# A change to a kernel

A Trainium2 kernel in Tile. Each change is traced through the code before it is run; then its result is given, and at the end why.

## The inputs

From the reference program:

~~~python
D_MODEL = 1024
BATCH = 1
SEQ = 1024
DEPTH = 1
DEC_BATCH = 8
DEC_SEQ = 4
PAST_LEN = 256
PAGE_SIZE = 128
R_HEADS = 8
R_HD = 64
R_WIDTH = R_HEADS * R_HD
LORA_W = 64
LORA_A = 64
SHIFT_COLS = 3 * R_WIDTH + LORA_W + LORA_A
GN_EPS = 64e-5
A_GROUPS = ((128, 1), (512, 4), (2048, 16))
N_GROUPS = 3
A_HEADS = 4
A_HD = 128
A_QKV_W = N_GROUPS * A_HEADS * A_HD
A_WIDTH = A_HEADS * A_HD
N_IN = SHIFT_COLS + R_WIDTH + 3 * A_QKV_W + A_WIDTH + 2 * D_MODEL
ALPHA = (2 * DEPTH) ** 0.25
BETA = (8 * DEPTH) ** -0.25
LN_EPS = 1e-5
NEG = -1e30
kernel_name = "rwkv7_dilated_attn_hybrid_step"
F32 = jnp.float32
_drawn_inputs = setup_inputs
def setup_inputs(seed: int = 0) -> dict:
    key = jax.random.key(seed)
    ks = jax.random.split(key, 32)
    n = lambda i, shape: jax.random.normal(ks[i], shape, F32)
    L = DEPTH
    col_scale = np.ones((N_IN,), np.float32)
    col_scale[2 * R_WIDTH:3 * R_WIDTH] = BETA
    v0 = SHIFT_COLS + R_WIDTH + 2 * A_QKV_W
    col_scale[v0:v0 + A_QKV_W] = BETA
    wb = [min(w, PAST_LEN) for (w, _) in A_GROUPS]
    return {
        "x_prompt": n(0, (BATCH, SEQ, D_MODEL)),
        "x_sample": n(1, (DEC_BATCH, DEC_SEQ, D_MODEL)),
        "cache_kv_g1": n(2, (L, DEC_BATCH, wb[0], 2, A_HEADS, A_HD)),
        "cache_kv_g2": n(3, (L, DEC_BATCH, wb[1], 2, A_HEADS, A_HD)),
        "cache_kv_g3": n(4, (L, DEC_BATCH, wb[2], 2, A_HEADS, A_HD)),
        "state_rwkv_wkv": 0.5 * n(5, (L, DEC_BATCH, R_HEADS, R_HD, R_HD)),
        "state_rwkv_shift": n(6, (L, DEC_BATCH, SHIFT_COLS)),
        "w_in": n(7, (L, D_MODEL, N_IN)) * (D_MODEL ** -0.5) * jnp.asarray(col_scale),
        "b_gate": 0.1 * n(8, (L, 2 * D_MODEL)),
        "mu_shift": jax.random.uniform(ks[9], (L, SHIFT_COLS), F32),
        "w0": jax.random.uniform(ks[10], (L, R_WIDTH), F32, -3.0, 1.0),
        "w_w2": n(11, (L, LORA_W, R_WIDTH)) * (LORA_W ** -0.5),
        "a0": 0.5 * n(12, (L, R_WIDTH)),
        "w_a2": n(13, (L, LORA_A, R_WIDTH)) * (LORA_A ** -0.5),
        "k_k": 0.85 + 0.05 * n(14, (L, R_WIDTH)),
        "k_a": 1.0 + 0.05 * n(15, (L, R_WIDTH)),
        "r_k": 0.1 * n(16, (L, R_HEADS, R_HD)),
        "lnx_g": 1.0 + 0.05 * n(17, (L, R_WIDTH)),
        "lnx_b": 0.02 * n(18, (L, R_WIDTH)),
        "w_oa": n(19, (L, R_WIDTH, D_MODEL)) * (R_WIDTH ** -0.5),
        "w_ob": n(20, (L, A_WIDTH, D_MODEL)) * (A_WIDTH ** -0.5),
        "w_out": n(21, (L, D_MODEL, D_MODEL)) * (D_MODEL ** -0.5) * BETA,
        "ln_g": 1.0 + 0.05 * n(22, (L, D_MODEL)),
        "ln_b": 0.02 * n(23, (L, D_MODEL)),
    }
def setup_inputs(seed=0):
    import zlib
    import numpy as np
    out = dict(_drawn_inputs(seed))
    spreads = {}
    factors = {'cache_kv_g1': 4.056,
     'cache_kv_g2': 6.054,
     'cache_kv_g3': 8.0,
     'b_gate': 8.0,
     'k_k': 13.905,
     'lnx_g': 7.474,
     'lnx_b': 28.673,
     'w_ob': 3.139,
     'ln_b': 2.913,
     'r_k': 3.765}
    for name, (base, spread) in spreads.items():
        noise = np.random.default_rng([zlib.crc32(name.encode()), seed]).standard_normal(out[name].shape)
        drawn = base * np.exp(spread * noise) if base else spread * noise
        out[name] = __import__('jax').numpy.asarray(drawn.astype(out[name].dtype))
    for name, factor in factors.items():
        out[name] = (out[name] * factor).astype(out[name].dtype)
    return out
~~~

## The kernel

This version passes the check below. Parts that the changes do not touch are left out, as marked.

~~~python
import itertools
import math
from contextlib import ExitStack
import numpy as np
import concourse.bass as bass
import concourse.tile as tile
from concourse import mybir
from concourse._compat import with_exitstack
F32 = mybir.dt.float32
F32R = mybir.dt.float32r
I32 = mybir.dt.int32
AF = mybir.ActivationFunctionType
ALU = mybir.AluOpType
AX = mybir.AxisListType
P = 128
D = 1024
KT = D // P
SEQ = 1024
NB = 8
NT = 4
NS = NB * NT
TOK = SEQ + NS
CH = TOK // 3
NCOL = 9344
PJ = 4
PIECE = 3
D_PN, D_KR, D_AT, D_G, D_W, D_INV, D_UP = 0.65, 1.81, 4.5, 0.2, 2.09, 1.3, 8.4
D_PM, D_HOP, D_ST, D_GN, D_IN, D_U0, D_MASK = 0.9, 1.25, 1.75, 12.6, 11.0, 1.2, 1.2
SMALL = 1.0
RS = 8
CDEC = math.exp(-0.5)
ALPHA = 2.0 ** 0.25
SCALE = 1.0 / math.sqrt(128.0)
NEG = -1e30
GN_EPS = 64e-5
LN_EPS = 1e-5
Q0, K0, V0 = 2176, 3712, 5248
ZA0, GR0, GA0 = 6784, 7296, 8320
def _constants():
    r = np.arange(P)
    ident = np.eye(P, dtype=np.float32)
    bones = (r[:, None] // 64 == r[None, :] // 64).astype(np.float32)
    cm = []
    for p in range(2):
        j, i = r[:, None] % 64, r[None, :] % 64
        kap = (r[None, :] // 64) == (1 - p)
        cm.append(np.where(kap, j < i, j <= i).astype(np.float32))
    rmask = np.ones((P, 512), np.float32)
    rmask[:, ::64] = 0.0
    i, j = r[:, None], r[None, :]
    prev = np.where(j >= i, 0.0, NEG)
    cur = np.where(j <= i, 0.0, NEG)
    m3 = np.where((i // 64 == j // 64) & (j <= i), 0.0, NEG)
    q, c1 = r[:, None, None] // 32, np.arange(8)[None, :, None]
    xinit = (np.arange(32)[None, None, :] == 4 * c1 + q).astype(np.float32).reshape(P, 256)
    cst = np.concatenate([ident, bones, cm[0], cm[1], rmask, xinit], 1)
    quad = np.where(i % 32 == j % 32, 0.25, 0.0)
    cst2 = np.concatenate([prev, cur, m3, quad], 1)
    return np.ascontiguousarray(cst, np.float32), np.ascontiguousarray(cst2, np.float32)
def _sample_mask():
    t = np.arange(P)[:, None] % NT
    pos = np.arange(256)[None, :]
    col = [pos[:, :128] >= t, pos % 4 == t, pos[:, :64] // 16 == t]
    new = np.arange(NT)[None, :]
    col += [new <= t, new == t, new == t]
    return np.ascontiguousarray(np.where(np.concatenate(col, 1), 0.0, NEG), np.float32)
CST, CST2 = _constants()
SMASK = _sample_mask()
XI0 = 1024
@with_exitstack
def tile_layer(ctx: ExitStack, tc: tile.TileContext, A: dict, O: list):
    nc = tc.nc
    V, S, G, T, SP = nc.vector, nc.scalar, nc.gpsimd, nc.tensor, nc.sync
    PSUM = bass.MemoryType.PSUM
    cpool = ctx.enter_context(tc.tile_pool(name="cpool", bufs=1))
    xpool = ctx.enter_context(tc.tile_pool(name="xpool", bufs=1))
    wpool = ctx.enter_context(tc.tile_pool(name="wpool", bufs=2))
    pspool = ctx.enter_context(tc.tile_pool(name="pspool", bufs=1, space=PSUM))
    dpool = ctx.enter_context(tc.tile_pool(name="dpool", bufs=1, space=bass.MemoryType.DRAM))
    uid = [0]
    def mk(pool, shape, tag, bufs=None, dt=F32):
        uid[0] += 1
        return pool.tile(list(shape), dt, tag=tag, name=f"{tag}_{uid[0]}", bufs=bufs)
    def ps(tag, cols=512, parts=P):
        pool = pspool if tag == "pj" else pp[0]
        return mk(pool, [parts, cols], tag, {"pj": PJ, "sc": 2, "g": 6 - PJ, "s": 1, "t": 2, "o": 1}[tag])
    ident = mk(cpool, [P, P], "ident")[:]
    def load_x(pool, i):
        n = P if i < 8 else NS
        t = mk(pool, [P, D], "m", 4)
        src = A["x_prompt"][0, i * P : (i + 1) * P, :] if i < 8 else A["x_sample"].rearrange("b t d -> (b t) d")
        SP.dma_start(t[:n, :], src)
        return t
    rw_stack = ctx.enter_context(ExitStack())
    rp = rw_stack.enter_context(tc.tile_pool(name="rp", bufs=1))
    pp = [rw_stack.enter_context(tc.tile_pool(name="pp1", bufs=1, space=PSUM))]
# ... lines 97 to 102 left out
    V.memset(zero[:], 0.0)
    for b in (ps("g"), ps("sc")):
        T.matmul(b[:], zero[:, 0:P], zero[:], start=True, stop=True)
    prow = mk(rp, [P, P], "so", 1)
    rows = []
    for name, n in (("mu_shift", 13), ("b_gate", 16), ("w0", 4), ("a0", 4), ("k_k", 4), ("k_a", 4), ("r_k", 4), ("lnx_g", 4), ("lnx_b", 4)):
        src = A[name]
        src = src[0].rearrange("h e -> (h e)") if name == "r_k" else src[0]
        rows.append((sum(r[1] for r in rows), n, src.rearrange("(a b) -> a b", b=P)))
    xhi = [mk(xpool, [P, 4, TOK], f"xhi{h}", dt=F32R) for h in range(2)]
    xlo = [mk(xpool, [P, 4, TOK], f"xlo{h}", dt=F32R) for h in range(2)]
    def put_x(i, xt):
        n = P if i < 8 else NS
        sl = slice(i * P, i * P + n)
        for h in range(2):
            b = ps(("g", "sc")[h])
            bv = b.rearrange("p (k t) -> p k t", k=4)[:, :, :n]
            for k in range(4):
                kk = 4 * h + k
                T.transpose(bv[:, k, :], xt[:n, kk * P : (kk + 1) * P], ident[:n, :n])
            hi = xhi[h][:, :, sl]
            S.activation(hi, bv, AF.Copy)
            V.tensor_tensor(xlo[h][:, :, sl], bv, hi.bitcast(F32), ALU.subtract)
    def rsqrt(y, x, t):
        V.tensor_scalar(y.bitcast(I32), x.bitcast(I32), -0.5, float(0x5F3759DF), ALU.mult, ALU.add)
        for _ in range(3):
            V.scalar_tensor_tensor(t, y, -0.5, x, ALU.mult, ALU.mult)
            V.tensor_tensor(t, t, y, ALU.mult)
            V.scalar_tensor_tensor(y, t, 1.5, y, ALU.add, ALU.mult)
    def load_w(src, n=4, queue=SP):
        raw = mk(wpool, [P, n, P], "wraw", 2)
        queue.dma_start(raw[:], src)
        hi = mk(wpool, [P, n, P], "whi", 3, dt=F32R)
        lo = mk(wpool, [P, n, P], "wlo", 3, dt=F32R)
        S.activation(hi[:], raw[:], AF.Copy)
        V.tensor_tensor(lo[:], raw[:], hi.bitcast(F32)[:], ALU.subtract)
        return hi, lo
    def w_cols(c0):
        return A["w_in"][0, :, c0 : c0 + P].rearrange("(k p) c -> p k c", p=P)
    def mm3(out, w, hi, lo, first=True, last=True, part=range(12)):
        for n in part:
            wi, x = ((0, hi), (1, hi), (0, lo))[n // 4]
            T.matmul(out, w[wi][:, n % 4, :], x[:, n % 4, :], start=first and n == 0, stop=last and n == 11)
    def project_steps(c0, consume, cut=1):
        banks = [ps("pj", CH) for c in range(3)]
        src = w_cols(c0)
        for h in range(2):
            w = load_w(src[:, 4 * h : 4 * h + 4, :])
            for c in range(3):
                sl = slice(c * CH, (c + 1) * CH)
                for n in range(cut):
                    part = range(12 * n // cut, 12 * (n + 1) // cut)
                    mm3(banks[c][:], w, xhi[h][:, :, sl], xlo[h][:, :, sl], h == 0, h == 1, part)
                    if h and n == cut - 1:
                        consume(c, banks[c])
                    yield
    def project(c0, consume):
        for _ in project_steps(c0, consume):
            pass
    zd = mk(dpool, [8, P, TOK], "zd")
    def silu(dst):
        def consume(c, b):
            t, t2 = mk(rp, [P, CH], "zt", 2), mk(rp, [P, CH], "zt", 2)
            S.activation(t2[:], b[:], AF.Tanh, scale=0.5)
            V.scalar_tensor_tensor(t[:], t2[:], 1.0, b[:], ALU.add, ALU.mult)
            SP.dma_start(dst[:, c * CH : (c + 1) * CH], t[:])
        return consume
# ... lines 170 to 173 left out
    def parameters():
        b = ps("g")
        T.transpose(b[:, 0:57], prow[0:57, :], ident[:57, :57])
        V.tensor_copy(prm[:], b[:, 0:57])
        V.tensor_scalar(der[:, OMM : OMM + 13], prm[:, MU : MU + 13], -1.0, 1.0, ALU.mult, ALU.add)
        V.tensor_scalar(der[:, HB : HB + 24], prm[:, BG : BG + 24], 0.5, None, ALU.mult)
        V.tensor_scalar(der[:, KA2 : KA2 + 4], prm[:, KA : KA + 4], -0.5, 1.0, ALU.mult, ALU.add)
        V.tensor_scalar(der[:, KAH : KAH + 4], prm[:, KA : KA + 4], 0.5, None, ALU.mult)
    def old_shift():
        b = ps("g")
        T.transpose(b[:, 0:104], srow[0:104, :], ident[:104, :104])
        V.tensor_copy(shT[:], b[:, 0:104])
# ... lines 186 to 210 left out
    for i in range(9):
        put_x(i, xload[i] if i < 3 else load_x(rp, i))
        for r, n, src in rows[2 * i - 6 : 2 * i - 4] if 3 <= i < 8 else ():
            SP.dma_start(prow[r : r + n, :], src)
    SP.dma_start(srow[0:104, :], A["state_rwkv_shift"][0].rearrange("b (a c) -> (b a) c", c=P))
    lor = mk(rp, [P, D], "m", 4)
    first = shifted(12, lor)
    for c in range(3):
        sl = slice(c * CH, (c + 1) * CH)
        bank = ps("pj", CH)
        for h in range(2):
            mm3(bank[:], w2[h], xhi[h][:, :, sl], xlo[h][:, :, sl], h == 0, h == 1)
# ... lines 223 to 244 left out
    def lora(outs, sl):
        pairs = ((lhi, lorh), (llo, lorh), (lhi, lorl))
        for n, (w, x) in enumerate(pairs):
            for out, half, j in outs:
                rows = slice(64 * half, 64 * half + 64)
                cols = slice(P * j, P * j + P)
                T.matmul(out, w[rows, cols], x[rows, sl], start=n == 0, stop=n == 2)
    def gate(dst, col):
        def consume(c, b):
            t = mk(rp, [P, CH], "zt", 2)
            S.activation(t[:], b[:], AF.Tanh, scale=0.5, bias=der[:, HB + col : HB + col + 1])
            SP.dma_start(dst[:, c * CH : (c + 1) * CH], t[:])
        return consume
    def unit(j, hf, M, st, out):
# ... lines 259 to 265 left out
        for c2 in range(4):
            T.matmul(pn[:, 2 * c2 : 2 * c2 + 2], sq[:, c2 * P : (c2 + 1) * P], bones[:, 0:P:64], start=True, stop=True)
        yield (0.4, 0.6)
        nt = mk(rp, [P, 24], "nt", 1)
        n2, rn, tn = nt[:, 0:8], nt[:, 8:16], nt[:, 16:24]
        V.tensor_scalar(n2, pn[:, 0:8], 1e-24, None, ALU.max)
        rsqrt(rn, n2, tn)
        rb = t_()
        V.tensor_copy(rb.rearrange("p (a b) -> p a b", a=8), rn.unsqueeze(2).to_broadcast([P, 8, 64]))
        pw, pa = ps("g"), ps("g")
        lora(((pw[:], 0, j), (pa[:], 1, j)), sl)
        yield (1.3, D_PN)
        sg = t_()
        S.activation(sg[:], pw[:], AF.Tanh, scale=0.5, bias=der[:, HW0 + j : HW0 + j + 1])
        ta = t_()
        S.activation(ta[:], pa[:], AF.Tanh, scale=0.5, bias=der[:, HA0 + j : HA0 + j + 1])
        V.tensor_scalar(sg[:], sg[:], 1.0, None, ALU.add)
        lam = t_()
        V.tensor_tensor_scan(lam[:], rmask, sg[:], 0.0, ALU.mult, ALU.add)
        Ei = t_()
        S.activation(Ei[:], lam[:], AF.Exp, scale=0.5 * CDEC)
        yield (0.0, D_KR)
        pn = ps("g")
        for c2 in range(4):
            T.transpose(pn[:, c2 * P : (c2 + 1) * P], rb[:, c2 * P : (c2 + 1) * P], ident)
        kkn = t_()
        V.scalar_tensor_tensor(kkn[:], Mk[:, sl], prm[:, KK + j : KK + j + 1], pn[:], ALU.mult, ALU.mult)
        bt = t_()
        V.scalar_tensor_tensor(bt[:], ta[:], 1.0, kkn[:], ALU.add, ALU.mult)
        f2 = t_()
        S.activation(f2[:], ta[:], AF.Identity, scale=der[:, KAH + j : KAH + j + 1], bias=der[:, KA2 + j : KA2 + j + 1])
        k2 = t_()
        V.tensor_tensor(k2[:], Mk[:, sl], f2[:], ALU.mult)
        BK = mk(rp, [P, 4, 4, 64], "BK", 1)
        V.scalar_tensor_tensor(BK[:, :, 1:3, :], c2p(bt), 0.5, c2p(Ei), ALU.mult, ALU.mult)
        V.tensor_tensor(BK[:, :, 0:4:3, :], c2p(k2), c2p(Ei), ALU.mult)
        yield (0.45, 0.0)
        while done["scan"] < 2 * j + hf - 1 or 0 not in M:
            yield None
        Mr = M[0]
        E = mk(rp, [P, 8, 65], "E", 2)
        G.memset(E[:, :, 0:1], 1.0)
        S.activation(E[:, :, 1:65], lam.rearrange("p (a b) -> p a b", a=8), AF.Exp, scale=-0.5 * CDEC)
        Ev = E.rearrange("p (a b) c -> p a b c", b=2)
        KR = mk(rp, [P, 4, 4, 64], "KR", 2)
        V.tensor_tensor(KR[:, :, 1:3, :], c2p(kkn), Ev[:, :, :, 0:64], ALU.mult)
        V.tensor_tensor(KR[:, :, 0:4:3, :], c2p(Mr[:, sl]), Ev[:, :, :, 1:65], ALU.mult)
        rk = t_()
        V.scalar_tensor_tensor(rk[:], Mr[:, sl], prm[:, RK + j : RK + j + 1], k2[:], ALU.mult, ALU.mult)
        done["prep"] += 1
        yield (0.0, D_AT)
        if j:
            later[2 * j + hf - 2]()
        AT = mk(rp, [P, 2, 8, P], "AT", 2)
        for h in range(2):
            pA = [ps("g") for e in range(2)]
            for q in range(4):
                c = 4 * h + q
                for e in range(2):
                    rows = slice(64 * e, 64 * e + 64)
                    T.matmul(
                        pA[e][:, q * P : (q + 1) * P],
                        BK[rows, c // 2, 2 * (c % 2) : 2 * (c % 2) + 2, :],
                        KR[rows, c // 2, 2 * (c % 2) : 2 * (c % 2) + 2, :],
                        start=True, stop=True,
                    )
            for e in range(2):
                V.tensor_tensor(
                    AT[:, e, 4 * h : 4 * h + 4, :].rearrange("p (a b) c -> p a b c", b=2),
                    pA[e].rearrange("p (a b c) -> p a b c", a=2, b=2),
                    cmask.unsqueeze(1).to_broadcast([P, 2, 2, P]),
                    ALU.mult,
                )
            yield (1.8 if j and not h else 0.9, D_MASK)
        masked.append((j, hf, AT))
        while done["norm"] < 2 * j + hf - 1 or 2 not in M:
            yield None
        Mv = M[2]
        bon = t_("bon", 2)
        pb = ps("g")
        T.matmul(pb[:], bones, rk[:], start=True, stop=True)
        V.tensor_tensor(bon[:], pb[:], Mv[:, sl], ALU.mult)
        yield (0.85, D_G)
        W = mk(rp, [P, 8, P], "W", 2)
        pv = ps("g")
        for c2 in range(4):
            T.transpose(pv[:, c2 * P : (c2 + 1) * P], Mv[:, 512 * hf + c2 * P : 512 * hf + (c2 + 1) * P], ident)
        for p in range(2):
            rows = slice(64 * p, 64 * p + 64)
            S.activation(W[rows, p::2, :], pv[rows, :].rearrange("p (a b) -> p a b", a=4), AF.Copy)
        yield (0.45, D_G)
        BT = mk(rp, [P, 8, P], "BT", 2)
        for h in range(2):
            pt = ps("g")
            for q in range(4):
                c = 4 * h + q
                T.transpose(pt[:, q * P : (q + 1) * P], BK[:, c // 2, 2 * (c % 2) : 2 * (c % 2) + 2, :], ident)
            S.activation(BT[:, 4 * h : 4 * h + 4, :], pt.rearrange("p (a b) -> p a b", a=4), AF.Copy)
            yield (0.45, D_W)
        out.append((j, hf, KR, AT, W, BT, E, bon, st))
    def inverse(j, hf, AT, out):
        Yd = mk(dpool, [2, 2, 2, 4, 32, 32], f"Yd{j}{hf}")
        Xd = mk(dpool, [2, 2, 2, 4, 32, 32], f"Xd{j}{hf}")
        blk = lambda p, b, w: AT[64 * (1 - p) + 32 * b : 64 * (1 - p) + 32 * b + 32, w, p::2, 64 * (1 - p) + 32 * b : 64 * (1 - p) + 32 * b + 32]
        for p in range(2):
            for b in range(2):
                SP.dma_start(Yd[p, b].rearrange("e c j i -> j e c i"), blk(p, b, slice(0, 2)))
        Y = mk(rp, [P, 32, 32], "Y", 1)
        for q in range(4):
            SP.dma_start(Y[32 * q : 32 * q + 32], Yd.rearrange("p b e c j i -> (p b e c) j i"))
        X = mk(rp, [P, 8, 32], "X", 1)
        SP.dma_start(X[:], A["cst"][:, XI0:].rearrange("p (a b) -> p a b", a=8))
        for r in range(31):
            m, n = r // 4 + 1, 31 - r
            tm = mk(rp, [P, 80], "tm", 2)[:, 0 : m * n].rearrange("p (a b) -> p a b", a=m)
            V.tensor_tensor(
                tm, Y[:, r : r + 1, r + 1 : 32].to_broadcast([P, m, n]), X[:, 0:m, r : r + 1].to_broadcast([P, m, n]), ALU.mult
            )
            V.tensor_tensor(X[:, 0:m, r + 1 : 32], X[:, 0:m, r + 1 : 32], tm, ALU.subtract)
            if r % 2:
                yield (0.0, D_INV)
        for q in range(4):
            SP.dma_start(
                Xd.rearrange("p b e c (a q) i -> q (p b e c) a i", q=4)[q],
# ... lines 390 to 392 left out
    def scan(j, hf, KR, AT, W, BT, E, bon, st, Xd, blk, out):
# ... lines 394 to 400 left out
        both = [quads[8 * p + n] for n in range(8) for p in range(2)]
        pk = ps("sc")
        for c2 in range(4):
            T.transpose(pk[:, c2 * P : (c2 + 1) * P], KR[:, c2, 1:3, :], ident)
        kT = mk(rp, [P, 512], "sz", 2).rearrange("p (a b) -> p a b", a=4)
        for p in range(2):
            u, v = slice(64 * (1 - p), 64 * (1 - p) + 64), slice(64 * p, 64 * p + 64)
            S.activation(kT[u], pk[v, :].rearrange("p (a b) -> p a b", a=4), AF.Copy)
        yield (0.45, 0.5)
        pm = ps("sc")
        for _, u, n, e, c in both:
            T.matmul(
                pm[u + 32 : u + 64, 32 * n : 32 * n + 32], AT[u : u + 32, e, c, u + 32 : u + 64], T1[u : u + 32, n, :],
                start=True, stop=True,
            )
        for p in range(2):
            u = 64 * (1 - p)
            S.activation(T1[u + 32 : u + 64], pm[u + 32 : u + 64, 0:256].rearrange("p (a b) -> p a b", a=8), AF.Copy, scale=-1.0)
        yield (0.5, D_PM)
        pg = ps("sc")
        for _, u, n, e, c in both:
            T.matmul(
                pg[u : u + 32, 32 * n : 32 * n + 32], T1[u + 32 : u + 64, n, :], AT[u + 32 : u + 64, e, c, u + 32 : u + 64],
                start=True, stop=True,
            )
        R0 = mk(rp, [P, 4, P], "R0", 1)
        pr = ps("g")
        for c2 in range(4):
            for e in range(2):
                for p in range(2):
                    u, v = slice(64 * (1 - p), 64 * (1 - p) + 64), slice(64 * p, 64 * p + 64)
                    T.matmul(
                        pr[u, c2 * P + 64 * e : c2 * P + 64 * e + 64], AT[v, e, 2 * c2 + p, u], W[v, 2 * c2 + p, 64 * e : 64 * e + 64],
                        start=True, stop=True,
                    )
        for p in range(2):
            u = 64 * (1 - p)
            S.activation(
                AT[u : u + 32, :, p::2, u + 32 : u + 64], pg[u : u + 32, 0:256].rearrange("p (a b c) -> p a b c", a=2, b=4), AF.Copy
            )
        S.activation(R0[:], pr.rearrange("p (a b) -> p a b", a=4), AF.Copy)
        yield (1.2, D_PM)
        chunks = [(c // 2, c % 2, e) for c2 in range(4) for e in range(2) for c in (2 * c2, 2 * c2 + 1)]
        pk = [ps("sc") for p in range(2)]
        for c2, p, e in chunks:
            u = slice(64 * (1 - p), 64 * (1 - p) + 64)
            T.matmul(
                pk[p][64 * e : 64 * e + 64, 64 * c2 : 64 * c2 + 64],
                kT[u, c2, 64 * e : 64 * e + 64], AT[u, e, 2 * c2 + p, u], start=True, stop=True,
            )
        pu = ps("g")
        for c2, p, e in chunks:
            u = slice(64 * (1 - p), 64 * (1 - p) + 64)
            T.matmul(
                pu[u, c2 * P + 64 * e : c2 * P + 64 * e + 64],
                AT[u, e, 2 * c2 + p, u], R0[u, c2, 64 * e : 64 * e + 64], start=True, stop=True,
            )
        for p in range(2):
            S.activation(KR[:, :, 1 + p, :], pk[p][:, 0:256].rearrange("p (a b) -> p a b", a=4), AF.Copy, scale=-1.0)
        S.activation(R0[:], pu.rearrange("p (a b) -> p a b", a=4), AF.Copy, scale=-1.0)
        yield (1.7, D_U0)
        Ot = mk(rp, [P, 4, P], "Ot", 2)
        for c in range(8):
            p, c2 = c % 2, c // 2
            u, v = slice(64 * (1 - p), 64 * (1 - p) + 64), slice(64 * p, 64 * p + 64)
            S0, S1 = st[c % 2], st[1 - c % 2]
            SD = mk(rp, [P, P], "SD", 1)
            S.activation(SD[:], S0[:], AF.Copy, scale=E[:, c, 64:65])
            pr = ps("sc")
            T.matmul(pr[:, 0:P], KR[:, c2, 2 * p : 2 * p + 2, :], S0[:], start=True, stop=True)
            V.tensor_tensor(W[u, c, :], pr[u, 0:P], R0[u, c2, :], ALU.add)
            S.activation(Ot[v, c2, :], pr[v, 0:P], AF.Copy)
            yield (0.2, D_HOP)
            pS = ps("sc")
            T.matmul(pS[:, 0:P], BT[:, c, :], W[:, c, :], start=True, stop=True)
            for e in range(2):
                d = slice(64 * e, 64 * e + 64)
                V.scalar_tensor_tensor(S1[d, d], pS[d, d], E[d, c, 64:65], SD[d, d], ALU.mult, ALU.add)
            yield (0.2, D_ST)
        def own():
            po = ps("sc")
            for c in range(8):
                c2, v = c // 2, slice(64 * (c % 2), 64 * (c % 2) + 64)
                for e in range(2):
                    T.matmul(
                        po[v, c2 * P + 64 * e : c2 * P + 64 * e + 64], AT[:, e, c, v], W[:, c, 64 * e : 64 * e + 64],
                        start=True, stop=True,
                    )
            V.tensor_tensor(Ot[:], Ot[:], po.rearrange("p (a b) -> p a b", a=4), ALU.add)
            out.append((j, hf, Ot, bon))
        later.append(own)
        if j == 3:
            own()
            yield (2.0, 0.0)
    def norm(j, hf, Ot, bon):
        sl = slice(512 * hf, 512 * hf + 512)
        t_ = lambda tag, n: mk(rp, [P, 512], tag, n)
        Og = Ot.rearrange("p a (b c) -> p (a b) c", b=2)
        m8 = mk(rp, [P, 8], "m8", 1)
        V.tensor_reduce(m8[:], Og, AX.X, ALU.add)
        V.tensor_scalar(m8[:], m8[:], 1.0 / 64.0, None, ALU.mult)
        V.tensor_tensor(Og, Og, m8.unsqueeze(2).to_broadcast([P, 8, 64]), ALU.subtract)
        sq = t_("sz", 2)
        S.activation(sq[:], Ot.rearrange("p a b -> p (a b)"), AF.Square)
        v8 = mk(rp, [P, 8], "v8", 1)
        V.tensor_reduce(v8[:], sq.rearrange("p (a b) -> p a b", a=8), AX.X, ALU.add)
        V.tensor_scalar(v8[:], v8[:], 1.0 / 64.0, GN_EPS, ALU.mult, ALU.add)
        nt = mk(rp, [P, 24], "nt", 1)
        r8 = nt[:, 0:8]
        rsqrt(r8, v8[:], nt[:, 8:16])
        V.tensor_tensor(Og, Og, r8.unsqueeze(2).to_broadcast([P, 8, 64]), ALU.mult)
        yield (0.0, D_GN)
        po = ps("g")
        for c2 in range(4):
            T.transpose(po[:, c2 * P : (c2 + 1) * P], Ot[:, c2, :], ident)
        y = Ot.rearrange("p a b -> p (a b)")
        S.activation(y, po[:], AF.Identity, scale=prm[:, LG + j : LG + j + 1], bias=prm[:, LB + j : LB + j + 1])
        V.tensor_tensor(y, y, bon[:], ALU.add)
        sz = t_("sz", 2)
        SP.dma_start(sz[:], zd[j, :, sl])
        V.tensor_tensor(y, y, sz[:], ALU.mult)
        SP.dma_start(yd[j, :, sl], y)
    def state_out(j, st):
        b = ps("g")
        T.transpose(b[:, 0:P], st[0][:], ident)
        so = mk(rp, [P, P], "so", 1)
        S.activation(so[:], b[:, 0:P], AF.Copy)
        for e in range(2):
            d = slice(64 * e, 64 * e + 64)
            S.dma_start(O[8][0, 0, 2 * j + e], so[d, d])
    fill = [(1664 + P * f, silu(zd[f])) for f in range(4)]
# ... lines 532 to 537 left out
    def sample_rows():
# ... lines 539 to 553 left out
        b = ps("g")
        T.matmul(b[:, 0:P], bones, tS.rearrange("p a b -> p (a b)"), start=True, stop=True)
        nf = lambda a: a.rearrange("p a b -> p (a b)")
        V.tensor_scalar(nf(nS), b[:, 0:P], 1e-24, None, ALU.max)
# ... lines 558 to 570 left out
        b = ps("g")
        T.matmul(b[:, 0:P], bones, tS.rearrange("p a b -> p (a b)"), start=True, stop=True)
        V.tensor_tensor(bns[:], b[:, 0:P].rearrange("p (a b) -> p a b", a=4), vS_, ALU.mult)
        vt = mk(rp, [P, SEQ], "m", 4)[:, 0 : 6 * P].rearrange("p (a b) -> p a b", a=6)
# ... lines 575 to 588 left out
        SP.dma_start(O[11][0].rearrange("s (a b) -> (s a) b", b=P), zo[13:117, :])
    pairs, ready, masked, inv, looped, later = {}, [], [], [], [], []
    done = {"unit": 0, "prep": 0, "scan": 0, "inv": 0, "norm": 0}
    def pair_tiles():
        for j in range(4):
            M, st = {}, [mk(rp, [P, P], f"st{i}", 2) for i in range(2)]
            for t in st:
                G.memset(t[:], 0.0)
            for c0, i, o in ((512, 1, 4), (0, 0, 0), (1024, 2, 8)):
                yield (lambda: True) if i == 1 else (lambda: done["prep"] >= 2 * j)
                m = mk(rp, [P, SEQ], "m", 4)
                yield from project_steps(c0 + P * j, shifted(o + j, m), PIECE)
                M[i] = m
                pairs[j] = M, st
    def products():
        pt = pair_tiles()
        gate_ = next(pt)
        while gate_ or fill:
            if gate_ and gate_():
                for _ in range(6 * PIECE):
                    next(pt)
                    yield
                gate_ = next(pt, None)
            elif fill:
                for _ in project_steps(*fill.pop(0), PIECE):
                    yield
            else:
                yield None
    def units():
        for u in range(8):
            j, hf = u // 2, u % 2
            while j not in pairs:
                yield None
            M, st = pairs[j]
            yield from unit(j, hf, M, st, ready)
            done["unit"] += 1
        while done["scan"] < 7:
            yield None
        yield from sample_rows()
    def inverses():
        for u in range(8):
            while len(masked) <= u:
                yield None
            yield 0.0, D_IN
            yield from inverse(*masked[u], inv)
            yield 0.0, D_UP
            done["inv"] += 1
    def scans():
        for u in range(8):
            while done["inv"] <= u or done["unit"] <= u:
                yield None
            args = ready[u]
            yield from scan(*args, *inv[u], looped)
            if args[1]:
                state_out(args[0], args[8])
                yield 0.1, 0.0
            done["scan"] += 1
    def norms():
        for u in range(8):
            while len(looped) <= u:
                yield None
            yield from norm(*looped[u])
            yield 0.45, 0.0
            done["norm"] += 1
    def run_streams():
        now, piece, small = 0.0, 72 * 0.148 / (6 * PIECE), 0.0
        streams, prods = [[0.0, scans()], [0.0, norms()], [0.0, inverses()], [0.0, units()]], products()
        own = (streams[0], streams[2])
        def step():
            nonlocal now, small
            for x in streams:
                if x[0] <= now and (small < SMALL or x in own or not prods):
                    r = next(x[1], 0)
                    if r == 0:
                        streams.remove(x)
                        return True
                    if r is not None:
                        now += r[0]
                        small += r[0]
                        x[0] = now + r[1]
                        return True
            return False
        while streams or prods:
            if not step():
                if prods and next(prods, 0) == 0:
                    prods = None
                now += piece
                small = max(0.0, small - piece)
    with tc.manual_schedule(engines={mybir.EngineType.PE}):
        run_streams()
    rw_stack.close()
    stash = ctx.enter_context(tc.tile_pool(name="stash", bufs=1))
    qS, kS, vS = (mk(stash, [P, 4, 3, NS], n) for n in ("qS", "kS", "vS"))
    hd_stack = ctx.enter_context(ExitStack())
    sp = hd_stack.enter_context(tc.tile_pool(name="sp", bufs=1))
    ap = hd_stack.enter_context(tc.tile_pool(name="ap", bufs=1))
    pp[0] = hd_stack.enter_context(tc.tile_pool(name="pp2", bufs=1, space=PSUM))
    cst2 = mk(sp, [P, 384], "cst2")
    SP.dma_start(cst2[:], A["cst2"][:, 0:384])
    m12, m3 = cst2[:, 0:256], cst2[:, 256:384]
    rec = {}
    def rec_load():
        Ss = mk(sp, [P, 32, 64], "Ss")
        kv = mk(sp, [P, NT, 5, 64], "kv")
        vv = mk(sp, [P, NT, 32], "vv")
        oo = mk(sp, [P, NT, 32], "oo")
        for vh in range(2):
            rows = slice(64 * vh, 64 * vh + 64)
            SP.dma_start(Ss[rows], A["state_rwkv_wkv"][0].rearrange("b h (w v) k -> w h b v k", w=2)[vh])
            SP.dma_start(kv[rows], vd.rearrange("h (b t) i k -> (h b) t i k", t=NT)[:, :, 0:5, :])
            SP.dma_start(vv[rows], vd.rearrange("h (b t) i (w v) -> w (h b) t i v", t=NT, w=2)[vh, :, :, 5, :])
        rec.update(S=Ss, kv=kv, vv=vv, oo=oo)
    def rec_step(t, w):
        Ss, kv, vv, oo = (rec[n] for n in ("S", "kv", "vv", "oo"))
        part = slice(8 * w, 8 * w + 8)
        R = Ss[:, part, :]
        bc = lambda i: kv[:, t, i, :].unsqueeze(1).to_broadcast([P, 8, 64])
        vb = lambda a: a.unsqueeze(2).to_broadcast([P, 8, 64])
        kvp = mk(sp, [P, 8, 64], "kvp", 2)
        G.tensor_tensor(kvp[:], vb(vv[:, t, part]), bc(3), ALU.mult)
        tm = mk(sp, [P, 8, 64], "rtm", 1)
        sa = mk(sp, [P, 8], "sa", 2)
# ... lines 711 to 719 left out
    def rec_some(n):
        for x in itertools.islice(rec_ops, n):
            tc.keep_in_program_order(x)
    def rec_out():
        Ss, oo = rec["S"], rec["oo"]
        od = mk(dpool, [8, NS, 64], "od")
        for vh in range(2):
            rows = slice(64 * vh, 64 * vh + 64)
            SP.dma_start(O[9][0].rearrange("b h (w v) k -> w h b v k", w=2)[vh], Ss[rows])
            SP.dma_start(od.rearrange("h (b t) (w v) -> w (h b) t v", t=NT, w=2)[vh], oo[rows])
        og = mk(sp, [P, 8, 64], "rtm", 1)[0:NS]
        SP.dma_start(og, od.rearrange("h s v -> s h v"))
# ... lines 732 to 753 left out
    DIL = (1, 4, 16)
    def classes(t, d):
        return t.rearrange("p (c i) -> p c i", c=d)
    def keep(tiles, tag, bufs, d, stash):
        def consume(c, b):
            n, t0 = npr(c), c * CH
            if c == 0:
                tiles[tag] = mk(ap, [P, SEQ], tag, bufs)
            dst = tiles[tag]
            S.activation(
                classes(dst[:], d)[:, :, t0 // d : (t0 + n) // d], b[:, 0:n].rearrange("p (i c) -> p c i", c=d), AF.Copy
            )
            if c == 2:
                V.tensor_copy(stash, b[:, n:CH])
        return consume
    def kv_out(g, h, which, tok, blocks):
        dst = O[2 + 2 * g][0, 0, :, which, h, :]
        if g == 0:
            SP.dma_start(dst, tok[:, 0, :])
        elif g == 1:
            SP.dma_start(dst.rearrange("(i c) e -> i c e", c=4), tok[:, blocks, :])
        else:
            for cl in range(2):
                SP.dma_start(
                    dst.rearrange("(i a c) e -> c i a e", a=8, c=2)[cl], tok[64 * cl : 64 * cl + 64, blocks, :]
                )
    def attend(h, g, qT, kT, vT, ml, os_):
# ... lines 781 to 789 left out
        def values():
            st["Vt"] = mk(ap, [P, 8, P], "Vt", 2)
            st["bt"] = mk(ap, [P, SEQ], "bt", 1)
            st["vs"] = mk(dpool, [SEQ, P], f"vs{g}{h}")
            V.transpose(st["bt"][:], vT[:])
        def values_out():
            bt, vs = st["bt"], st["vs"]
            for i in range(4):
                rows = slice(32 * i, 32 * i + 32)
                S.dma_start(
                    vs[:, rows].rearrange("(j t) x -> t j x", t=32), bt[rows, :].rearrange("t (j x) -> t j x", x=32)
                )
        def values_in():
            S.dma_start(st["Vt"][:], st["vs"].rearrange("(b p) e -> p b e", p=P))
            kv_out(g, h, 1, st["Vt"][:, 7:8, :] if g == 0 else st["Vt"], (None, slice(1, 8, 2), slice(0, 8))[g])
        def old_keys():
            st["bt"] = mk(ap, [P, SEQ], "bt", 1)
            w = len(kb) * P
            src = kT.rearrange("p (b x) -> p b x", b=8)[:, kb[0] : 8 : kb[1] - kb[0] if len(kb) > 1 else 1, :]
            V.transpose(st["bt"][:, 0:w].rearrange("p (b x) -> p b x", x=P), src)
        def old_keys_out():
            n, w = (4, 4, 2)[g], len(kb) * P
            dst = O[2 + 2 * g][0, 0, :, 0, h, :].rearrange("(j t c) e -> t c j e", t=32, j=n)
            for i in range(4):
                rows = slice(32 * i, 32 * i + 32)
                S.dma_start(dst[:, :, :, rows], st["bt"][rows, 0:w].rearrange("t (c j x) -> t c j x", j=n, x=32))
        def scores(blocks):
            if blocks[0] == 0:
# ... lines 818 to 821 left out
            for i in blocks:
                n = P * len(keys[i])
                parts.append((i, n, b[:, off : off + n]))
                off += n
            for i, n, r in parts:
                T.matmul(r, qT[:, i * P : (i + 1) * P], kT[:, keys[i][0] * P : keys[i][0] * P + n], start=True, stop=True)
            for i, n, r in parts:
                V.tensor_tensor_reduce(
# ... lines 830 to 832 left out
            nm = mk(ap, [P, 4], "nm", 2)
            V.tensor_scalar(nm[:, 0 : len(blocks)], ml[:, g, 0, blocks[0] : blocks[-1] + 1], -SCALE, None, ALU.mult)
            for x, i in enumerate(blocks):
                n = P * len(keys[i])
                S.activation(
                    Sm[:, i, 0:n], Sm[:, i, 0:n], AF.Exp, scale=SCALE, bias=nm[:, x : x + 1], accum_out=ml[:, g, 1, i : i + 1]
                )
        pieces = [(i, m, ks[m]) for i, ks in enumerate(keys) for m in range(len(ks))]
        def turn(x):
            part = pieces[x : x + 4]
            b = ps("t")
            for n, (i, m, _) in enumerate(part):
                T.transpose(b[:, n * P : (n + 1) * P], st["Sm"][:, i, m * P : (m + 1) * P], ident)
            PT = mk(ap, [P, 512], "PT", 2)
            w = len(part) * P
            if (x // 4) % 2:
                S.activation(PT[:, 0:w], b[:, 0:w], AF.Copy)
            else:
                V.tensor_copy(PT[:, 0:w], b[:, 0:w])
            st["PT", x] = PT
        def weigh(x):
            PT = st["PT", x]
            for n, (i, m, kb_) in enumerate(pieces[x : x + 4]):
                if m == 0 and i == 0:
                    os_.append(mk(ap, [P, SEQ], "o", 4))
                if m == 0 and i % 4 == 0:
                    st["po"] = ps("o")
                po, o = st["po"], os_[g]
                T.matmul(
                    po[:, (i % 4) * P : (i % 4 + 1) * P], st["Vt"][:, kb_, :], PT[:, n * P : (n + 1) * P],
                    start=m == 0, stop=m == len(keys[i]) - 1,
                )
                if i % 4 == 3 and m == len(keys[i]) - 1:
                    S.activation(o[:, (i // 4) * 512 : (i // 4 + 1) * 512], po[:], AF.Copy)
        def both(f, g_):
            return lambda: (f(), g_())
        n = 4 if g == 2 else 2
        sc = [(lambda i: lambda: scores(list(range(i, i + n))))(i) for i in range(0, 8, n)]
        steps += [values, sc[0], values_out, sc[1], values_in] + sc[2:] + [old_keys]
        xs = list(range(0, len(pieces), 4))
        last = old_keys_out
        for x in xs:
# ... lines 875 to 881 left out
    def cache(g, which, h, u):
        last = g == 2 and which == 1
        c = mk(sp, [P, 8, P], "c3" if last else "kc", 1 if last else 2)
        src = A[f"cache_kv_g{g + 1}"][0, :, :, which, h, :]
# ... lines 886 to 895 left out
    def cache_keys(g, h, u):
# ... lines 897 to 899 left out
        for i in range(4):
# ... lines 901 to 907 left out
            else:
                for m in range(4):
                    t0 = 32 * i + 16 * (m % 2)
                    own = c[t0 : t0 + 16, :, 32 * (m // 2) : 32 * (m // 2) + 32]
                    SP.dma_start(own, src[:, :, e].rearrange("b (t m) x -> m t b x", m=16)[m])
        return c
    def s_scores(h, g, Sa, sm):
        n = (128, 256, 64)[g]
        off = (0, 128, 384)[g]
        rows = 64 if g == 2 else P
        st = {}
        def turn(u, q):
            if q == 0:
                st["c"] = cache_keys(g, h, u)
            kt = st["kt", q] = mk(sp, [P, 512], "KT", 2)
            V.transpose(kt[:, 0 : 4 * rows], st["c"][:, 4 * q : 4 * q + 4, :].rearrange("p b n -> p (b n)"))
        def score(u, q):
            if u == 0 and q == 0:
                st["b"] = ps("s")
            kt = st["kt", q]
            nb = 4 * rows // n
            for i in range(nb):
                bb = 4 * u + nb * q + i
                s_, r = bb // 4, slice(32 * (bb % 4), 32 * (bb % 4) + 32)
                T.matmul(
                    st["b"][r, s_ * n : s_ * n + n], qS[:, h, g, :], kt[:, i * n : i * n + n],
                    start=True, stop=True, tile_position=(0, r.start),
                )
        def mask():
            if g == 0:
                Sa[0] = mk(sp, [P, 2, 460], "Sa")
            V.tensor_tensor_reduce(
                out=Sa[0][:, :, off : off + n], in0=st["b"][:, 0 : 2 * n].rearrange("p (s n) -> p s n", s=2),
                in1=smask[:, off : off + n].unsqueeze(1).to_broadcast([P, 2, n]), scale=1.0,
                scalar=NEG, op0=ALU.add, op1=ALU.max, accum_out=sm[:, g : g + 1],
            )
        def new():
            b = st["b"][:, 2 * n : 2 * n + 24]
            for gg in range(3):
                for x in range(4):
                    r = slice(32 * x, 32 * x + 32)
                    T.matmul(
                        b[r].rearrange("p (s n) -> p s n", s=2)[:, :, 4 * gg : 4 * gg + 4],
                        qS[:, h, gg, :], kS[:, h, gg, :].rearrange("p (s b t) -> p b s t", s=2, b=4)[:, x],
                        start=True, stop=True, tile_position=(0, r.start),
                    )
        def new_weights():
            b = st["b"][:, 2 * n : 2 * n + 24]
            V.tensor_tensor_reduce(
                out=Sa[0][:, :, 448:460], in0=b.rearrange("p (s n) -> p s n", s=2),
                in1=smask[:, 448:460].unsqueeze(1).to_broadcast([P, 2, 12]), scale=1.0,
                scalar=NEG, op0=ALU.add, op1=ALU.max, accum_out=sm[:, 3:4],
            )
            V.tensor_reduce(sm[:, 4:5], sm[:, 0:4], AX.X, ALU.max)
            V.tensor_scalar(sm[:, 4:5], sm[:, 4:5], -SCALE, None, ALU.mult)
            for s_ in range(2):
                S.activation(Sa[0][:, s_], Sa[0][:, s_], AF.Exp, scale=SCALE, bias=sm[:, 4:5], accum_out=sm[:, 5 + s_ : 6 + s_])
            V.reciprocal(sm[:, 5:7], sm[:, 5:7])
        def both(u):
            score(u, 0)
            score(u, 1)
# ... lines 969 to 976 left out
    def s_values(h, Sa, sm):
        st = {}
        def turn_new():
            kvn = st["kvn"] = mk(sp, [96, 2, P], "kvn", 1)
            b = ps("t")
            for i, src in enumerate((kS, vS)):
                T.transpose(b[0:96, i * P : (i + 1) * P], src[:, h], ident)
            S.activation(kvn[:], b[0:96, 0 : 2 * P].rearrange("p (a b) -> p a b", a=2), AF.Copy)
            for g in range(3):
                SP.dma_start(O[3 + 2 * g][0].rearrange("b t w h e -> (b t) w h e")[:, :, h, :], kvn[32 * g : 32 * g + 32])
            c = st["c3"] = cache(2, 1, h, 0)
            for g in range(3):
                for t in range(NT):
                    SP.dma_start(c[64 + 4 * g + t : 65 + 4 * g + t], kvn[32 * g + t : 32 * g + 32 : NT, 1, :])
        def turn(s_):
# ... lines 992 to 995 left out
            PT = st["PT"][s_]
# ... lines 997 to 1006 left out
        def pv(bb, i, v, first, last, behind=False):
            s_, r = bb // 4, slice(32 * (bb % 4), 32 * (bb % 4) + 32)
            n = v.shape[0]
            x = T.matmul(st["po"][s_][r, 0:P], st["PT"][s_][0:n, i, r], v, start=first, stop=last, tile_position=(0, r.start))
            if behind:
                tc.keep_in_program_order(x)
        def pv0():
            st["po"] = [ps("o"), ps("s")]
            c = st["c0"]
            for bb in range(NB):
                pv(bb, 0, c[:, bb, :], True, False)
            pv1(0)
            st["c1"] = cache(1, 1, h, 1)
        def pv1(u):
            c = st["c1"]
            for a in (1, 0):
                for bb in range(4 * u, 4 * u + 4):
                    pv(bb, 1 + a, c[:, 2 * (bb % 4) + a, :], False, False, u == 1 and (a, bb) != (1, 4))
        def pv2():
            pv1(1)
            c = st["c3"]
            for bb in range(NB):
                pv(bb, 3, c[0:76, bb, :], False, True, True)
            on = st["on"] = mk(sp, [P, 2, P], "son", 1)
            for s_ in range(2):
                S.activation(on[:, s_], st["po"][s_][:, 0:P], AF.Copy, scale=sm[:, 5 + s_ : 6 + s_])
        def out():
            b = ps("t")
            for s_ in range(2):
                T.transpose(b[:, s_ * P : (s_ + 1) * P], st["on"][:, s_], ident)
            zs = mk(sp, [P, 2, NS], "zs", 1)
            SP.dma_start(zs[:, 0], zd[4 + h, :, SEQ:TOK])
            sb = lambda a: a.rearrange("p (s b t) -> p s b t", s=2, b=4)
            own = b[:, 0:288].rearrange("p (s b x) -> p s b x", s=2, b=4)[:, :, :, 0:NT]
            V.tensor_tensor(sb(zs[:, 1]), own, sb(zs[:, 0]), ALU.mult)
            SP.dma_start(yd[4 + h, :, SEQ:TOK], zs[:, 1])
        return [turn_new, lambda: turn(0), lambda: turn(1), pv0, pv2, out]
# ... lines 1044 to 1063 left out
    def combine(h, N, os_):
        M = mk(ap, [64, 16], "nM", 1)
# ... lines 1066 to 1080 left out
        def load(g):
            cb[g] = mk(ap, [P, SEQ], "cb", 2)
            SP.dma_start(cb[g][:], cd[0][g : g + 1, :].to_broadcast([P, SEQ]) if g < 3 else zd[4 + h, :, 0:SEQ])
        def weight(g):
            nat = cb[g].rearrange("p (i c) -> p c i", c=DIL[g])
            oc = classes(os_[g][:], DIL[g])
            V.tensor_tensor(oc, oc, nat, ALU.mult)
            if g:
                yv = y.rearrange("p (i c) -> p c i", c=DIL[g])
                V.tensor_tensor(yv, yv, oc, ALU.add)
        def last():
            V.tensor_tensor(y[:], y[:], cb[3][:], ALU.mult)
            SP.dma_start(yd[4 + h, :, 0:SEQ], y[:])
# ... lines 1094 to 1098 left out
    def interleave(products, slots, rec=1):
        done = 0
        total = len(steps)
        for n, _ in enumerate(products):
            while steps and done < (n + 1) * total // slots:
                steps.pop(0)()
                done += 1
            rec_some(rec)
    def in_turn(*gens):
        for g in gens:
            yield from g
    rec_load()
    for h in range(4):
        ml = mk(ap, [P, 3, 2, 8], "ml", 2)
        N = mk(ap, [64, 2, 3, 16], "N", 2)
# ... lines 1114 to 1143 left out
    def split(raw, hi, lo):
        S.activation(hi, raw, AF.Copy)
        V.tensor_tensor(lo, raw, hi.bitcast(F32), ALU.subtract)
    def load_y(b, hi, lo, stage, n):
        for t0 in range(0, TOK, n):
            m = min(n, TOK - t0)
            raw = stage()[:, :, 0:m]
            SP.dma_start(raw, yd[4 * b : 4 * b + 4, :, t0 : t0 + m].rearrange("k p t -> p k t"))
            split(raw, hi[:, :, t0 : t0 + m], lo[:, :, t0 : t0 + m])
    def branch(b, hi, lo, w, mix, room):
        cols = lambda d_: load_w(w[0, :, d_ * P : (d_ + 1) * P].rearrange("(k p) c -> p k c", p=P), queue=S) if d_ < 8 else None
        ahead = [cols(0), cols(1)]
        for d_ in range(8):
            wd = ahead.pop(0)
            for c in range(3):
                sl = slice(c * CH, (c + 1) * CH)
                pb = ps("pj", CH)
                mm3(pb[:], wd, hi[:, :, sl], lo[:, :, sl])
                if c == 0:
# ... lines 1163 to 1182 left out
    op = ctx.enter_context(tc.tile_pool(name="op", bufs=1, reuse_waits="tile"))
# ... lines 1184 to 1191 left out
    opsum = ctx.enter_context(tc.tile_pool(name="opsum", bufs=1, space=PSUM))
# ... lines 1193 to 1196 left out
    def sample_loads():
        SP.dma_start(quad[:], A["cst2"][:, 384:512])
        SP.dma_start(xs[:], A["x_sample"].rearrange("b t (x c) -> x (b t) c", x=4))
        for x, ln in enumerate(("ln_g", "ln_b")):
            SP.dma_start(lq[:, x], A[ln].rearrange("o (x c) -> x o c", x=4).to_broadcast([4, NS, 256]))
    raws = []
    def sample_product(k):
        for x in range(4):
            T.matmul(
                so[32 * x : 32 * x + 32, 0:256], mix[k // 4][:, k % 4, SEQ:TOK], raws[k][:, 256 * x : 256 * x + 256],
                start=k == 0, stop=k == 7,
            )
    for n, _ in enumerate(branch(1, ah, al, A["w_ob"], mix, room)):
        k = n // 3
        if n % 3 == 0:
# ... lines 1212 to 1214 left out
            split(raw[:], wh[k // 4][:, k % 4, :], wl[:, k, :])
        if n % 3 == 2 and k % 2:
            for x in range(max(k - 3, 0), k - 1) if k > 1 else ():
                sample_product(x)
# ... lines 1219 to 1226 left out
    def scale_of(mv):
        S.activation(mv[:, 2:3], mv[:, 1:2], AF.Sqrt, bias=eps[:])
        V.reciprocal(mv[:, 2:3], mv[:, 2:3])
    def sample_norm():
        V.scalar_tensor_tensor(xs[:], xs[:], 4.0 * ALPHA, so[:, 0:256], ALU.mult, ALU.add)
        st1 = mk(op, [P, 6], "bss")
        mv = mk(op, [P, 4], "mvs")
        V.bn_stats(st1[:], xs[:])
        V.bn_aggr(mv[:, 0:2], st1[:])
        T.matmul(so[:, 0:1], quad[:], mv[:, 0:1], start=True, stop=True)
        V.tensor_tensor(mv[:, 2:3], mv[:, 0:1], so[:, 0:1], ALU.subtract)
        V.scalar_tensor_tensor(mv[:, 1:2], mv[:, 2:3], mv[:, 2:3], mv[:, 1:2], ALU.mult, ALU.add)
        V.tensor_copy(mv[:, 0:1], so[:, 0:1])
        T.matmul(so[:, 0:1], quad[:], mv[:, 1:2], start=True, stop=True)
        V.tensor_copy(mv[:, 1:2], so[:, 0:1])
        scale_of(mv)
# ... lines 1243 to 1245 left out
    CUT = 608
    for i in range(8):
# ... lines 1248 to 1256 left out
        for c, (c0, c1) in enumerate(zip(parts, parts[1:])):
            cs = slice(c0, c1)
            pb = ps("pj", c1 - c0)
            prods = []
            for k in range(KT):
                wk = wh[k // 4][:, k % 4, cs]
                prods += [(mh, k, wk), (ml_, k, wk), (mh, k, wl[:, k, cs])]
            for x, (a, k, wk) in enumerate(prods):
                T.matmul(pb[:], a[:, k], wk, start=x == 0, stop=x == len(prods) - 1)
            V.scalar_tensor_tensor(xt[:, cs], xt[:, cs], 4.0 * ALPHA, pb[:], ALU.mult, ALU.add)
            V.bn_stats(stt[:, c, :], xt[:, cs])
# ... lines 1268 to 1270 left out
        mv = mk(op, [P, 4], "mv", 2)
        V.bn_aggr(mv[:, 0:2], stt[:, 0 : len(parts) - 1])
        a, b = slice(CUT, D), slice(0, CUT)
        V.scalar_tensor_tensor(xt[:, a], xt[:, a], mv[:, 0:1], lng[:, a], ALU.subtract, ALU.mult)
# ... lines 1275 to 1283 left out
_INS = ["x_prompt", "x_sample", "cache_kv_g1", "cache_kv_g2", "cache_kv_g3", "state_rwkv_wkv", "state_rwkv_shift",
        "w_in", "b_gate", "mu_shift", "w0", "w_w2", "a0", "w_a2", "k_k", "k_a", "r_k", "lnx_g", "lnx_b",
        "w_oa", "w_ob", "w_out", "ln_g", "ln_b"]
_KV = [(1, 1, 128, 2, 4, 128), (1, NB, NT, 2, 4, 128), (1, 1, 512, 2, 4, 128), (1, NB, NT, 2, 4, 128),
       (1, 1, SEQ, 2, 4, 128), (1, NB, NT, 2, 4, 128)]
_OUTS = [(1, SEQ, D), (NB, NT, D)] + _KV + [(1, 1, 8, 64, 64), (1, NB, 8, 64, 64), (1, 1, 1664), (1, NB, 1664)]
def kernel(**inputs):
# ... lines 1291 to 1296 left out
    ins = {
        n: nc.dram_tensor(f"in_{n}_dram", a.shape, mybir.dt.from_np(a.dtype), kind="ExternalInput").ap() for n, a in data.items()
    }
    outs = [nc.dram_tensor(f"out_{i}_dram", s, F32, kind="ExternalOutput").ap() for i, s in enumerate(_OUTS)]
    with tile.TileContext(nc) as tc:
        tile_layer(tc, ins, outs)
    r = run_bass_kernel_spmd(nc, [arrays], core_ids=[0])
    return tuple(r.results[0][f"out_{i}_dram"] for i in range(len(_OUTS)))
~~~

## The check

Each version is built for the chip and then run in the instruction-level simulator with its race detector on. The run must end, and the outputs must be finite and agree with the reference within bounds. A version can fail by a data race, a semaphore race, a deadlock, NaN or inf, wrong values, a read of memory that it has not written, or a refusal by the build. The simulator fills memory that was never written with NaN and refuses most reads of bytes that still belong to an earlier tile. Tile gives a tile its slot at its first write; tiles of one tag take their slots in the order in which the code first writes them, while other ready work may be reordered; a deadlock over slots is found when the kernel is built.

## Change 1, to the kernel above

~~~diff
--- before.py
+++ after.py
@@ -317,26 +317,25 @@
         if j:
             later[2 * j + hf - 2]()
         AT = mk(rp, [P, 2, 8, P], "AT", 2)
+        pA = [[ps(t) for e in range(2)] for t in ("g", "pj")]
+        for c in range(8):
+            for e in range(2):
+                rows = slice(64 * e, 64 * e + 64)
+                T.matmul(
+                    pA[c // 4][e][:, c % 4 * P : (c % 4 + 1) * P],
+                    BK[rows, c // 2, 2 * (c % 2) : 2 * (c % 2) + 2, :],
+                    KR[rows, c // 2, 2 * (c % 2) : 2 * (c % 2) + 2, :],
+                    start=True, stop=True,
+                )
         for h in range(2):
-            pA = [ps("g") for e in range(2)]
-            for q in range(4):
-                c = 4 * h + q
-                for e in range(2):
-                    rows = slice(64 * e, 64 * e + 64)
-                    T.matmul(
-                        pA[e][:, q * P : (q + 1) * P],
-                        BK[rows, c // 2, 2 * (c % 2) : 2 * (c % 2) + 2, :],
-                        KR[rows, c // 2, 2 * (c % 2) : 2 * (c % 2) + 2, :],
-                        start=True, stop=True,
-                    )
             for e in range(2):
                 V.tensor_tensor(
                     AT[:, e, 4 * h : 4 * h + 4, :].rearrange("p (a b) c -> p a b c", b=2),
-                    pA[e].rearrange("p (a b c) -> p a b c", a=2, b=2),
+                    pA[h][e].rearrange("p (a b c) -> p a b c", a=2, b=2),
                     cmask.unsqueeze(1).to_broadcast([P, 2, 2, P]),
                     ALU.mult,
                 )
-            yield (1.8 if j and not h else 0.9, D_MASK)
+        yield (2.7 if j else 1.8, D_MASK)
         masked.append((j, hf, AT))
         while done["norm"] < 2 * j + hf - 1 or 2 not in M:
             yield None
@@ -478,7 +477,7 @@
                 V.scalar_tensor_tensor(S1[d, d], pS[d, d], E[d, c, 64:65], SD[d, d], ALU.mult, ALU.add)
             yield (0.2, D_ST)
         def own():
-            po = ps("sc")
+            po = ps("pj")
             for c in range(8):
                 c2, v = c // 2, slice(64 * (c % 2), 64 * (c % 2) + 64)
                 for e in range(2):
~~~

### Trace

1. The diff, in order.
 - In `unit`, `pA` becomes a 2 by 2 list: `pA[0]` is two "g" tiles and `pA[1]` two "pj" tiles, each [128, 512] fp32. All four exist before any is masked.
 - The 16 score matmuls run as one loop over `c` in 0..7 and `e` in 0..1, indexed `pA[c // 4][e]`, columns `c % 4 * P`.
 - The masking `V.tensor_tensor` reads `pA[h][e]`; `AT` is written as before.
 - The two yields, one per `h`, become one: `(2.7 if j else 1.8, D_MASK)`.
 - In `scan`'s `own`, `po` moves from tag "sc" to tag "pj".

2. Tags and sizes. `ps` takes "pj" from `pspool` with `PJ` = 4 slots, and gives "g" 6 - 4 = 2 and "sc" 2. That is 8 slots, and a 512-column fp32 tile is 2048 bytes, one bank. The other "pj" tiles are `CH` = 1056 / 3 = 352 columns, 1408 bytes, already padded to one bank. The wider tile therefore adds no bank, and the total stays at 8.

3. Indices of the new loop. For c = 0 the target is `pA[0][e][:, 0:128]`; for c = 3 it is columns 384:512; c = 4 gives `pA[1][e][:, 0:128]`; c = 7 gives columns 384:512. The operands `BK[rows, c // 2, ...]` and `KR[rows, c // 2, ...]` match the old c = 4h + q. The mask reads four written blocks of each tile, so no unwritten byte is read. Every matmul has `start=True` over its own columns, and nothing accumulates across them, so the cleared bits cost nothing here. Values close correctly.

4. Engines. The readers of "pj" tiles are VectorE operations with one PSUM input each: `pA[h][e]` with `cmask`, and `Ot` with `po`. The Trainium skill allows VectorE one tensor input from PSUM, so both are legal.

5. `own`. It opens one "pj" tile, writes 16 products to it, and `V.tensor_tensor(Ot[:], Ot[:], po...)` reads it. All eight c and both e write, covering v and 64e columns: partitions 0..127, columns 0..511. When called through `later[...]()` it comes just before `pA`. Its release needs a VectorE read after matmuls that come before `pA` on TensorE, so it can always be met. At most one slot is wanted by it at a time. No trouble from `own` alone.

6. Does the count of "pj" slots suffice? The other holder is `project_steps`: `banks = [ps("pj", CH) for c in range(3)]`. A bank gets its slot at its first matmul. With `cut` = `PIECE` = 3 there are 2 × 3 × 3 = 18 pieces. Pieces 1 to 3 open bank 0, 4 to 6 bank 1, 7 to 9 bank 2. For `h` = 1, `consume(c, banks[c])` comes only after the last part: at piece 12 for bank 0, 15 for bank 1, 18 for bank 2. So after pieces 7 to 11 three banks are open, none consumable, and one "pj" slot is left. After pieces 4 to 6 and 12 to 14 two are open, and two are left.

7. `unit` writes two "pj" tiles with no yield between: c = 4, e = 0 takes one slot, c = 4, e = 1 another. Both are released only by the masking, which needs c = 7. The question is whether that step can fall after pieces 7 to 11 of a projection.

8. The schedule is fixed Python, so it can be run for the first unit. `pair_tiles` projects column block 512 (i = 1), then 0 (i = 0), then 1024 (i = 2). `pairs[0]` is set when the first is complete, and unit (0, 0) starts in the second. That projection is 18 pieces of `piece` = 72 × 0.148 / 18 = 0.592, about 10.7 units of time. The unit's printed delays before its wait are 0.4 + 0.6, 1.3 + 0.65, 1.81 and 0.45, about 5.2; lines 259 to 265 are left out, but a stage of a few units still leaves it waiting at `0 not in M`.

9. `M[0]` is set when the generator is resumed after piece 18, in `gate_ = next(pt, None)`. The next gate, `done["prep"] >= 2 * j`, is 0 >= 0, so the same call goes on to piece 1 of the third projection. Call the time then t. The next `step()` lets the unit build `KR` and reach `yield (0.0, D_AT)`, due at t + 4.5. The other streams have no `masked`, `ready` or `looped` entry yet, so only pieces advance time.

10. After piece n the time is t + 0.592(n - 1). At n = 8 that is t + 4.144, too early; at n = 9 it is t + 4.736, due. `small` is 0 by then, below `SMALL`, and j = 0 skips `later`. So the score step runs right after piece 9: banks 0, 1 and 2 are all open with only their `h` = 0 half issued. The bad window is 7 to 11, so a shift of a piece or two does not leave it.

11. Slots at that point: bank 0, bank 1 and bank 2 hold three, `pA[1][0]` takes the fourth at c = 4, e = 0, and `pA[1][1]` wants a fifth. To free one, either pieces 10 to 12 must complete bank 0, or c = 5 to 7 must complete `pA[1][0]` so that it can be masked. All of those are TensorE instructions later in the code.

12. Can TensorE go past the blocked matmul? The streams run under `tc.manual_schedule(engines={mybir.EngineType.PE})`, which names exactly this engine and takes the order from the code. The matmul of c = 4, e = 1 therefore stands before every instruction that would release a slot. Its slot waits for those, and they wait for it.

13. The old code is consistent with this: its `pA` took the two "g" slots, masked them, and reused them for the second half, each release needing only earlier matmuls plus VectorE. "pj" was left to the projections.

14. Later units. Seven more score steps fall among further projections or `fill` projections, each with five of eighteen states bad, so even a differently timed first unit would leave several chances of the same cycle.

15. Weighing. Shapes, indices, values, engine rules and `own` all close. The slot count does not: three banks of an open projection plus two score tiles make five against four slots, with the TensorE order fixed. The left-out lines of `unit` affect only how early the unit reaches its wait. The expected outcome is a cycle over "pj" slots found when the kernel is built.

Verdict before the run: it deadlocks (chance of passing: 6 in 100).

### Result

The version deadlocked.

~~~text
DeadlockException: Deadlock detected!
Tile st0_292_1663 (needed by I-1665, InstMemset from kernel.py::595) is waiting for a slot of tag 'st0' of pool 'rp' (bufs=2); all of that tag's slots are held by st0_126_785, st0_67_385.
Tile st1_293_1664 (needed by I-1666, InstMemset from kernel.py::595) is waiting for a slot of tag 'st1' of pool 'rp' (bufs=2); all of that tag's slots are held by st1_127_786, st1_68_386.
Tile E_369_2028 (needed by I-2029, InstMemset from kernel.py::307) is waiting for a slot of tag 'E' of pool 'rp' (bufs=2); all of that tag's slots are held by E_115_664, E_182_1027.
Tile X_282_1598 (needed by I-1599, InstDMACopy from kernel.py::376) is waiting for a slot of tag 'X' of pool 'rp' (bufs=1); all of that tag's slots are held by X_149_882.
Tile whi_172_997 (needed by I-999, InstActivation from kernel.py::137) is waiting for a slot of tag 'whi' of pool 'wpool' (bufs=3); all of that tag's slots are held by whi_124_731, whi_134_796, whi_144_863.
Tile pj_122_708 (needed by I-718, InstMatmult from kernel.py::324) is waiting for a slot of tag 'pj' of pool 'pspool' (bufs=4); all of that tag's slots are held by pj_109_651, pj_110_652, pj_111_653, pj_121_707.
Tile wraw_227_1227 (needed by I-1228, InstDMACopy from kernel.py::134) is waiting for a slot of tag 'wraw' of pool 'wpool' (bufs=2); all of that tag's slots are held by wraw_171_995, wraw_198_1116.
If the tiles on a line above must be live at the same time, raise bufs= for their tag or give some of them another tag.
  line 1300, in kernel: with tile.TileContext(nc) as tc:
~~~

## Why change 1 failed

Another version passed the same check. Against the failing version:

~~~diff
--- before.py
+++ after.py
@@ -25,7 +25,7 @@
 PJ = 4
 PIECE = 3
 D_PN, D_KR, D_AT, D_G, D_W, D_INV, D_UP = 0.65, 1.81, 4.5, 0.2, 2.09, 1.3, 8.4
-D_PM, D_HOP, D_ST, D_GN, D_IN, D_U0, D_MASK = 0.9, 1.25, 1.75, 12.6, 11.0, 1.2, 1.2
+D_PM, D_HOP, D_ST, D_GN, D_IN, D_U0, D_MASK = 0.9, 1.4, 2.0, 12.6, 11.0, 1.2, 1.2
 SMALL = 1.0
 RS = 8
 CDEC = math.exp(-0.5)
@@ -317,25 +317,26 @@
         if j:
             later[2 * j + hf - 2]()
         AT = mk(rp, [P, 2, 8, P], "AT", 2)
-        pA = [[ps(t) for e in range(2)] for t in ("g", "pj")]
-        for c in range(8):
-            for e in range(2):
-                rows = slice(64 * e, 64 * e + 64)
-                T.matmul(
-                    pA[c // 4][e][:, c % 4 * P : (c % 4 + 1) * P],
-                    BK[rows, c // 2, 2 * (c % 2) : 2 * (c % 2) + 2, :],
-                    KR[rows, c // 2, 2 * (c % 2) : 2 * (c % 2) + 2, :],
-                    start=True, stop=True,
-                )
         for h in range(2):
+            pA = [ps("g") for e in range(2)]
+            for q in range(4):
+                c = 4 * h + q
+                for e in range(2):
+                    rows = slice(64 * e, 64 * e + 64)
+                    T.matmul(
+                        pA[e][:, q * P : (q + 1) * P],
+                        BK[rows, c // 2, 2 * (c % 2) : 2 * (c % 2) + 2, :],
+                        KR[rows, c // 2, 2 * (c % 2) : 2 * (c % 2) + 2, :],
+                        start=True, stop=True,
+                    )
             for e in range(2):
                 V.tensor_tensor(
                     AT[:, e, 4 * h : 4 * h + 4, :].rearrange("p (a b) c -> p a b c", b=2),
-                    pA[h][e].rearrange("p (a b c) -> p a b c", a=2, b=2),
+                    pA[e].rearrange("p (a b c) -> p a b c", a=2, b=2),
                     cmask.unsqueeze(1).to_broadcast([P, 2, 2, P]),
                     ALU.mult,
                 )
-        yield (2.7 if j else 1.8, D_MASK)
+            yield (1.8 if j and not h else 0.9, D_MASK)
         masked.append((j, hf, AT))
         while done["norm"] < 2 * j + hf - 1 or 2 not in M:
             yield None
@@ -652,11 +653,11 @@
     def run_streams():
         now, piece, small = 0.0, 72 * 0.148 / (6 * PIECE), 0.0
         streams, prods = [[0.0, scans()], [0.0, norms()], [0.0, inverses()], [0.0, units()]], products()
-        own = (streams[0], streams[2])
+        own, prep = (streams[0], streams[2]), streams[3]
         def step():
             nonlocal now, small
             for x in streams:
-                if x[0] <= now and (small < SMALL or x in own or not prods):
+                if x[0] <= now and (small < SMALL or x in own or not prods or x is prep and done["prep"] > len(masked)):
                     r = next(x[1], 0)
                     if r == 0:
                         streams.remove(x)
~~~

The rule is in the message and the code: a tile's slot frees only after its last access (for these "pj" tiles a read) has run, and "pj" has `PJ` = 4 slots.

At the stop `pj_109`, `pj_110` and `pj_111` are the three `banks` of one open projection. `pj_121` is `pA[1][0]`, and `pj_122`, wanted by matmul I-718, is `pA[1][1]`. That is five tiles for four slots. Numbering places the event: `E_115` is the first unit's, then KR, rk and AT, two "g" tiles, then 121 and 122. The next `wraw`/`whi` (`whi_124`) comes later, so the projection had only its `h` = 0 half issued.

No slot can free. The banks are consumed only after `h` = 1 matmuls, and `pA[1][0]` only after c = 7 is multiplied. All of these are TensorE instructions behind I-718, and `tc.manual_schedule(engines={mybir.EngineType.PE})` keeps TensorE in code order. The lines on `st0`, `E`, `X`, `whi` and `wraw` are likely consequences.

The repair restores `pA = [ps("g") for e in range(2)]` per `h`, masking each pair before the next. The second pair then waits only on VectorE reads of matmuls already issued, and "pj" keeps a spare bank. That cures the cycle. `own` still takes "pj" in the passing version; it needs one tile at a time.

On a chip. The build stops while the instructions are being ordered, so no program exists and nothing reaches a chip.

The trace in hindsight. Steps 6 to 12 decided it. None of them is false. Two earlier steps are worded too widely, without effect on the slot count: step 2 gives every other "pj" tile `CH` columns, but the output product takes `pb = ps("pj", c1 - c0)`; and step 4 names only VectorE readers of "pj" tiles, which holds for the new tiles, while `silu` and `gate` also read the projection banks with `S.activation`. Recounted: 72 × 0.148 / 18 = 0.592; the delays sum to 5.21; t + 4.144 falls short of 4.5 and t + 4.736 passes it, so the scores follow piece 9; three banks stay open after pieces 7 to 11, five of eighteen states. The tile numbers agree: `pj_121` comes before `whi_124`, the projection's second weight load.

The result bears out step 12: TensorE could not pass the blocked matmul. Step 8 used a guess at left-out lines of `unit`. Step 14's "Seven more score steps fall among further projections" is not run, and the left-out `fill` lines make it unproved. Step 5's finding that `own` alone is no trouble is borne out in the simulator: the passing version keeps it on "pj".

To carry over. When a multi-tile step moves to a tag that a suspended generator also holds, count the tiles open at each yield against the slots, and check that every release depends only on instructions earlier in the fixed engine order.
